# A change to a kernel

A Trainium2 kernel in raw Bass. Each change is traced through the code before it is run; then its result is given, and at the end why.

## The inputs

From the reference program:

~~~python
D_MODEL = 1024
BATCH = 1
SEQ = 2048
DEPTH = 1
DEC_BATCH = 1
DEC_SEQ = 32
PAST_LEN = 128
CHUNK = 64
QBLK = 128
MIX_WIDTH = D_MODEL
MLA_HEADS = 8
MLA_NOPE = 64
MLA_ROPE = 32
MLA_V = 64
Q_LORA = 384
KV_LORA = 256
ROPE_BASE = 10000.0
MLA_OUT = MLA_HEADS * MLA_V
MLA_IN = Q_LORA + KV_LORA + MLA_ROPE
MLA_SCALE = (MLA_NOPE + MLA_ROPE) ** -0.5
RWKV_HEADS = 8
RWKV_N = 64
RWKV_DIM = RWKV_HEADS * RWKV_N
DECAY_LORA = 64
AAA_LORA = 64
GATE_LORA = 128
RWKV_IN = 3 * RWKV_DIM + DECAY_LORA + AAA_LORA + GATE_LORA
IN_WIDTH = MLA_IN + RWKV_IN
N_GROUPS = 4
EXPERTS_PER_GROUP = 8
N_EXPERTS = N_GROUPS * EXPERTS_PER_GROUP
TOP_K = 2
D_EXPERT = 256
MOE_BLK = 256
LN_EPS = 1e-5
RMS_EPS = 1e-6
GN_EPS = 64e-5
NEG_INF = -1e30
DN_ALPHA = (2 * DEPTH) ** 0.25
DN_BETA = (8 * DEPTH) ** -0.25
kernel_name = "hybrid_mla_rwkv7_hmoe_stream_step"
F32 = jnp.float32
~~~

The reference program's inputs, by name, type and shape:

~~~text
x_prompt: float32 [1, 2048, 1024]
x_sample: float32 [1, 32, 1024]
cache_ckv: float32 [1, 1, 128, 256]
cache_kpe: float32 [1, 1, 128, 32]
state_wkv: float32 [1, 1, 8, 64, 64]
state_shift: float32 [1, 1, 1792]
w_in: float32 [1, 1024, 2464]
q_norm_g: float32 [1, 384]
kv_norm_g: float32 [1, 256]
w_uq: float32 [1, 384, 8, 96]
w_ukv: float32 [1, 256, 8, 128]
mu_shift: float32 [1, 1792]
w0: float32 [1, 512]
w2: float32 [1, 64, 512]
a0: float32 [1, 512]
a2: float32 [1, 64, 512]
g2: float32 [1, 128, 512]
k_k: float32 [1, 512]
k_a: float32 [1, 512]
r_k: float32 [1, 8, 64]
lnx_g: float32 [1, 512]
lnx_b: float32 [1, 512]
w_o: float32 [1, 1024, 1024]
ln1_g: float32 [1, 1024]
ln1_b: float32 [1, 1024]
w_gr: float32 [1, 1024, 4]
b_gr: float32 [1, 4]
w_er: float32 [1, 1024, 32]
b_er: float32 [1, 32]
w_eg: float32 [1, 32, 1024, 256]
w_eu: float32 [1, 32, 1024, 256]
w_ed: float32 [1, 32, 256, 1024]
ln2_g: float32 [1, 1024]
ln2_b: float32 [1, 1024]
~~~

## The kernel

This version passes the check below. Parts that the changes do not touch are left out, as marked.

~~~python
from contextlib import ExitStack
import numpy as np
import concourse.bass as bass
from concourse import mybir
F32 = mybir.dt.float32
I32 = mybir.dt.int32
ALU = mybir.AluOpType
ACT = mybir.ActivationFunctionType
AX = mybir.AxisListType
P = 128
D = 1024
SEQ, DEC, PAST = 2048, 32, 128
NT = SEQ // P + 1
TOK = NT * P
H = 8
NOPE, ROPE, VD = 64, 32, 64
QK = NOPE + ROPE
QL, KVL = 384, 256
CQ, CKV = QL // P, KVL // P
# ... lines 20 to 26 left out
NBLK = (ASSIGN + NE * (P - 1)) // P
# ... lines 28 to 117 left out
class Steps:
    def __init__(self, nc, ctx, name, names=None):
        self.sem = ctx.enter_context(nc.semaphore(name))
        self.name, self.names, self.seen = name, STEPS.get(name, ()) if names is None else names, 0
        self.per = len(self.names)
    def mark(self, ins, name):
        assert self.names[self.seen] == name, (self.name, self.seen, name)
        self.seen += 1
        ins.then_inc(self.sem, 1)
# ... lines 127 to 129 left out
    def done(self, turn, name):
        return self.per * (turn + 1) + self.names.index(name) + 1
class Dmas:
    def __init__(self, nc, ctx, name, n, start=0):
        self.sem = ctx.enter_context(nc.semaphore(name))
        self.n, self.start = n, start
    def go(self, ins):
        ins.then_inc(self.sem, 16)
    def done(self, turn):
        return 16 * self.n * (turn + 1 + self.start)
class Turn:
# ... lines 141 to 149 left out
    def _wait(self, counts, name, turn):
        v = self.known.get((counts.sem.name, name, turn))
# ... lines 152 to 154 left out
    def do(self, ins, name):
        self.own.mark(ins, name)
        self.eng.wait_ge(self.own.sem, self.own.done(self.i, name))
    def mark(self, ins, name):
        self.own.mark(ins, name)
    def w(self, steps, name):
        self._wait(steps, name, 0)
    def w0(self, steps, name):
        self._wait(steps, name, -1)
    def next_done(self, steps, name):
        self._wait(steps, name, 1)
# ... lines 166 to 204 left out
def layered(eng, count, stages, order):
    for _, _, steps, _ in stages:
        if steps is not None:
            eng.sem_inc(steps.sem, steps.per)
# ... lines 209 to 211 left out
        for letter, lag, steps, body in stages:
# ... lines 213 to 235 left out
def mixer(nc, io, scr):
    with ExitStack() as ctx:
        def sb(name, shape, dt=F32):
            return ctx.enter_context(nc.sbuf_tensor("mx_" + name, shape, dt))
        bank = [ctx.enter_context(nc.psum_tensor(f"mx_bank{b}", [P, 512], F32)) for b in range(8)]
# ... lines 241 to 247 left out
        ident = sb("ident", [P, P])
# ... lines 249 to 298 left out
        S = sb("S", [P, 4, VD])
# ... lines 300 to 313 left out
        ten, vec, act, pol = B["tensor"], B["vector"], B["scalar"], B["gpsimd"]
        oten, ovec, oact = (Steps(nc, ctx, "heads_" + n) for n in ("tensor", "vector", "scalar"))
        consts = Dmas(nc, ctx, "mx_consts", 13)
        w_part = [ctx.enter_context(nc.semaphore(f"mx_w_part{k}")) for k in range(5)]
        setup = ctx.enter_context(nc.semaphore("mx_setup"))
        passed = ctx.enter_context(nc.semaphore("mx_passed"))
        first_x, first_xT = (ctx.enter_context(nc.semaphore("mx_first_" + n)) for n in ("x", "xT"))
        biases = ctx.enter_context(nc.semaphore("mx_biases"))
# ... lines 322 to 339 left out
        def _(sp):
# ... lines 341 to 394 left out
            def rwkv(t):
                t.ahead((vec, "state_in", -1), (vec, "state", 0))
                i = t.i if isinstance(t.i, int) else sp.snap(t.i)
# ... lines 398 to 405 left out
            def heads_out(t):
                t.ahead((ovec, "gated", 0))
                col = bass.ds(t.i * P if isinstance(t.i, int) else sp.snap(t.i * P), P)
                yield
                t.w(ovec, "gated")
                rwkv_out.go(sp.dma_start(scr["rwT"].rearrange("(c p) n -> p c n", p=P)[:, :, col], ys[:]))
            layered(sp, NT, (("a", 0, None, project), ("b", 1, None, rwkv), ("c", 2, None, heads_out)), "abcabcaba")
            for d in (mla_out, rwkv_out, edge_out, state_out):
                sp.wait_ge(d.sem, d.done(NT - 1))
            sp.wait_ge(x_in.sem, x_in.done(NT + 1))
        @block.gpsimd
        def _(g):
# ... lines 418 to 420 left out
            g.wait_ge(consts.sem, consts.done(0))
# ... lines 422 to 442 left out
        def _(a):
            a.wait_ge(consts.sem, consts.done(0))
            a.activation(negh[:], par[:, 20:28], ACT.Copy, scale=0.5).then_inc(biases, 1)
            a.activation(mu1[:], mu, ACT.Copy, scale=-1.0, bias=1.0).then_inc(biases, 1)
            a.activation(own2[:, 0, :], lev0, ACT.Copy).then_inc(biases, 1)
            a.activation(own2[:, 1, :], incl, ACT.Copy).then_inc(biases, 1)
            a.activation(kah[:, 0, :], kac, ACT.Copy, scale=0.5).then_inc(biases, 1)
            a.activation(kah[:, 1, :], kac, ACT.Copy, scale=-0.5, bias=1.0).then_inc(biases, 1)
            a.wait_ge(biases, 6)
            a.wait_ge(setup, 5)
            for k in range(2):
                a.wait_ge(first_x, k + 1)
                a.activation(xT[:, 4 * k:4 * k + 4, :], b4[k], ACT.Copy).then_inc(first_xT, 1)
            def project(t):
# ... lines 457 to 467 left out
                for k, b, c0, c1 in GROUPS:
                    t.w(aten, f"pr_proj{k}")
                    t.mark(a.activation(pr[:, c0:c1, 1:P + 1], b4[b][:, 0:c1 - c0, :], ACT.Copy), f"pr{k}")
# ... lines 471 to 473 left out
                a.activation(edge[:, 0, :], pr[:, :, DEC], ACT.Copy)
                t.mark(a.activation(edge[:, 1, :], pr[:, :, P], ACT.Copy), "edges")
# ... lines 476 to 478 left out
                t.mark(a.activation(qn[:], b4[2], ACT.Copy), "q_nope")
                yield
                for k in range(2):
                    t.w(aten, f"x_transposed{k}")
                    t.mark(a.activation(xT[:, 4 * k:4 * k + 4, :], b4[k], ACT.Copy), f"xT{k}")
                    yield
                t.w(aten, "ckv_tokens")
                t.mark(a.activation(ckt[:], bank[2][:, 0:KVL + ROPE], ACT.Copy), "ckv_tokens")
            def rwkv(t):
# ... lines 488 to 490 left out
                def own(name, c0, c1):
                    for c in range(c0, c1):
                        ins = a.activation(u[:, c, :], pr[:, c, 1:P + 1], ACT.Copy, scale=mu1[:, c:c + 1])
# ... lines 494 to 535 left out
                t.mark(a.activation(gg[:], b4[6], ACT.Copy), "g_out")
                yield
                t.w(ten, "v_tokens")
                t.mark(a.activation(vt[:], b8[4], ACT.Copy), "v_tokens")
                yield
                t.w(ten, "b_tokens")
                t.mark(a.activation(bt[:], b8[7], ACT.Copy), "b_tokens")
                yield
                t.w(ten, "k_tokens")
                t.mark(a.activation(kt[:], b8[4], ACT.Copy), "k_tokens")
                yield
                for c in range(2):
                    t.w(ten, f"G{c}")
                    t.mark(a.activation(Gs[:, 4 * c:4 * c + 4, :], b8[4][:, 0:4, :], ACT.Copy), f"G{c}")
                    yield
                    t.w(ten, f"SA{c}")
                    t.mark(a.activation(SA[:, 4 * c:4 * c + 4, :], b8[5][:, 0:4, :], ACT.Copy), f"SA{c}")
# ... lines 553 to 556 left out
                t.mark(a.activation(ys[:], b4[7], ACT.Copy), "y")
                yield
                t.mark(a.activation(gk[:], gg[:], ACT.Copy), "g_kept")
# ... lines 560 to 572 left out
        def _(pe):
            pe.wait_ge(consts.sem, consts.done(0))
# ... lines 575 to 581 left out
            def transposed(k):
                for c in range(4):
                    ins = pe.transpose(b4[k][:, c, :], x[:, (4 * k + c) * P:(4 * k + c + 1) * P], ident[:, :])
                return ins
            pe.wait_ge(x_in.sem, x_in.done(0))
# ... lines 587 to 589 left out
            def project(t):
                first_tile = isinstance(t.i, int) and t.i == 0
# ... lines 592 to 600 left out
                for c in range(CKV):
# ... lines 602 to 609 left out
                for c in range(CKV):
                    ins = pe.matmul(b4[3][:, 3, :], rmsw[:, 1, :], sq5[:, CQ + c, :], start=(c == 0), stop=(c == CKV - 1))
# ... lines 612 to 647 left out
                for c in range(CKV):
                    pe.transpose(bank[2][:, c * P:(c + 1) * P], ckv[:, c, :], ident[:, :])
                t.mark(pe.transpose(bank[2][:, KVL:KVL + ROPE], kpe[:], ident[0:32, 0:32]), "ckv_tokens")
            heads = [(q, r, slice(64 * r, 64 * r + 64)) for q in range(4) for r in range(2)]
            blocks = [(4 * c + q, q, slice(64 * c, 64 * c + 64), hs) for c in range(2) for q, _, hs in heads]
            def by_halves(dst, w, src):
                pe.sem_inc(passed, 1)
                for r in range(2):
                    hs = slice(64 * r, 64 * r + 64)
# ... lines 657 to 669 left out
            def rwkv(t):
                def G(c):
                    pe.sem_inc(passed, 1)
                    for q in range(4):
                        k = 4 * c + q
                        for start in (True, False):
                            for r in range(2):
                                hs = slice(64 * r, 64 * r + 64)
# ... lines 678 to 689 left out
                def state_add(c):
                    pe.sem_inc(passed, 1)
                    for q in range(4):
                        k = 4 * c + q
                        for start in (True, False):
                            for r in range(2):
                                hs = slice(64 * r, 64 * r + 64)
# ... lines 697 to 702 left out
                def y(c):
                    for q in range(4):
                        k = 4 * c + q
                        for part in range(3):
                            for r in range(2):
                                hs = slice(64 * r, 64 * r + 64)
# ... lines 709 to 823 left out
        def _(v):
            v.wait_ge(consts.sem, consts.done(0))
            v.wait_ge(biases, 6)
            v.wait_ge(setup, 5)
            def project(t):
# ... lines 829 to 844 left out
                for c in range(CKV):
# ... lines 846 to 976 left out
                t.w(oact, "y_gain")
                do(v.tensor_tensor(ys[:], ys[:], bon[:], ALU.add), "y_bonus")
                t.w(act, "g_kept")
                do(v.tensor_tensor(ys[:], ys[:], gk[:], ALU.mult), "gated")
            layered(v, NT, (("a", 0, avec, project), ("b", 1, vec, rwkv), ("c", 2, ovec, heads_out)), VEC_ORDER)
def transposed_out(scr):
    return scr["attn"].rearrange("t n -> (t n)").rearrange("(n t) -> n t", t=TOK)
def attention(nc, io, scr):
    KT = SEQ // P + 2
    attnT = transposed_out(scr)
    AHEAD, SB, TB = 4, 5, 2
    LAG = 3
    NP, NPT = 4, 14
    BURST = 3
    def groups(j):
        if j == NT - 1:
            return [(KT - 2, 2, DEC)]
        return [(k, min(4, j + 1 - k), P) for k in range(0, j + 1, 4)]
    chunks = [(j, h, g) for j in range(NT) for h in range(2) for g in range(len(groups(j)))]
    count = len(chunks)
    place = {c: n for n, c in enumerate(chunks)}
    def width(n):
        j, h, g = chunks[n]
        k0, k, last = groups(j)[g]
        return (k - 1) * P + last, g == len(groups(j)) - 1 and j < NT - 1
# ... lines 1002 to 1018 stand in the diff
        for n in range(steps):
            names += ahead(n + AHEAD) if n + AHEAD < count else []
            names += before(n) + (at(n) if n < count else []) + after(n)
        return names
    def none(n):
        return []
    def pv_names(n):
        first = sum(share.get(m, 0) for m in range(n))
        out = []
# ... lines 1028 to 1034 stand in the diff
    def sum_names(n):
        if n < LAG - 1 or n - LAG + 1 >= count or not ends(n - LAG + 1):
            return []
# ... lines 1038 to 1051 stand in the diff
            return ctx.enter_context(nc.sbuf_tensor("at_" + name, shape, dt))
        bank = [ctx.enter_context(nc.psum_tensor(f"at_bank{b}", [P, 512], F32)) for b in range(8)]
        ident = sb("ident", [P, P])
        lat = sb("lat", [P, CKV, KT * P])
        kT = [sb(f"kT{h}", [P, KT * P]) for h in range(2)]
        qT = [sb(f"qT{h}", [P, TOK]) for h in range(2)]
        w = sb("w", [P, CKV, 4 * 64])
        vals = sb("vals", [P, KT, P])
# ... lines 1060 to 1063 left out
        total = sb("total", [P, 1])
        rec = sb("rec", [P, 1])
        ones = sb("ones", [P, 64])
        wide = sb("wide", [P, 2, 64])
        recb = sb("recb", [P, P])
        zero = sb("zero", [P, 64])
        PQ = sb("PQ", [P, NP, 4 * P])
        PT = sb("PT", [P, NPT, 4, P])
# ... lines 1072 to 1078 stand in the diff
        o_out = Dmas(nc, ctx, "at_o_out", 1, 1)
# ... lines 1080 to 1099 stand in the diff
                t.ahead((ten, "V4", -1), (ten, last_scores, -1))
                i = t.i if isinstance(t.i, int) else sp.snap(t.i)
                heads = [bass.ds(2 * t.i + h if isinstance(t.i, int) else sp.snap(t.i * 2 + h), 1) for h in range(2)]
                yield
                t.w0(ten, "V4")
                for h, one in enumerate(heads):
# ... lines 1106 to 1111 stand in the diff
                q_in.go(sp.dma_start(qT[1][64:P, :], q1[0:NOPE]))
                q_in.go(sp.dma_start(qT[1][32:64, :], q1[NOPE:QK]))
            def stores(t, woven_in):
                t.ahead((vec, last_out, 0))
                rows = bass.ds(t.i * P if isinstance(t.i, int) else sp.snap(t.i * P), P)
                yield
                t.w(vec, last_out)
                o_out.go(sp.dma_start(attnT[rows, :], o_sb[:].rearrange("p a n -> p (a n)")))
            woven(sp, turns, None, None, loads, stores, "abab")
            sp.wait_ge(o_out.sem, o_out.done(turns - 1))
        @block.gpsimd
        def _(g):
# ... lines 1124 to 1127 left out
            g.memset(kT[1][0:32, :], 0.0).then_inc(setup, 1)
            g.memset(qT[1][0:32, :], 0.0).then_inc(setup, 1)
            g.wait_ge(setup, 6)
            def turn(t):
                for n in range(count):
# ... lines 1133 to 1141 left out
        def _(a):
            a.wait_ge(setup, 6)
            def turn(t):
                for n in range(5):
                    t.w(ten, f"K{n}")
                    wd = min(512, KT * P - 512 * n)
                    a.activation(kT[0][0:NOPE, 512 * n:512 * n + wd], bank[n][0:NOPE, 0:wd], ACT.Copy)
                    t.mark(a.activation(kT[1][64:P, 512 * n:512 * n + wd], bank[n][64:P, 0:wd], ACT.Copy), f"K{n}")
                for n in range(steps + 1):
                    if n < count:
# ... lines 1152 to 1155 left out
                        if n >= NP:
                            t.w(ten, f"PT{n - NP}")
                        bias = nms[:, j, h:h + 1]
                        b = bank[n % SB]
                        full = wd - 64 if corner else wd
                        ins = a.activation(PQ[:, n % NP, 0:full], b[:, 0:full], ACT.Exp, bias=bias, scale=SCALE,
                                           accum_out=sums[:, j, h, 1 + gi:2 + gi])
                        if corner:
# ... lines 1164 to 1171 stand in the diff
                        else:
                            t.w0(vec, last_out)
                        t.mark(a.activation(recb[:], bank[7][:, P:2 * P], ACT.Copy), f"rec{j}")
# ... lines 1175 to 1181 stand in the diff
                k0 = groups(j)[gi][0]
                wd, _ = width(n)
                if n >= SB:
                    t.w(act, f"exp{n - SB}")
                t.mark(pe.matmul(bank[n % SB][:, 0:wd], qT[h][keys(h), j * P:(j + 1) * P],
                                 kT[h][keys(h), k0 * P:k0 * P + wd], start=True, stop=True), f"S{n}")
            def transposes(t, n):
                wd, corner = width(n)
                t.w(act, f"exp{n}")
                if n >= TB:
                    t.w(vec, f"PT{n - TB}")
                if corner:
                    t.w(pol, f"corner{n}")
                for c in range(0, wd, P):
                    rows = min(P, wd - c)
                    ins = pe.transpose(bank[SB + n % TB][0:rows, c:c + P], PQ[:, n % NP, c:c + rows], ident[:, :])
                t.mark(ins, f"PT{n}")
            def values(t):
                for j in range(NT):
                    gs = groups(j)
                    for gi, (k0, k, last) in enumerate(gs):
# ... lines 1203 to 1217 stand in the diff
                            yield
            def row_rec(t, j):
                t.w(vec, f"rec_wide{j}_1")
                t.mark(pe.transpose(bank[7][:, P:2 * P], wide[:].rearrange("p a n -> p (a n)"), ident[:, :]), f"recT{j}")
            def turn(t):
                t.arrived(w_in)
                t.w0(vec, last_out)
# ... lines 1225 to 1230 stand in the diff
                    t.mark(ins, f"K{n}")
                for n in range(5):
                    b = bank[5 + n % 3]
                    if n >= 3:
                        t.w(vec, f"V{n - 3}")
                    for k in range(4 * n, min(4 * n + 4, KT)):
                        for c in range(CKV):
                            ins = pe.matmul(b[:, (k % 4) * P:(k % 4 + 1) * P], lat[:, c, k * P:(k + 1) * P],
                                            w[:, c, P:2 * P], start=(c == 0), stop=(c == CKV - 1))
# ... lines 1240 to 1245 stand in the diff
                v = values(t)
                for n in range(steps):
                    if n + AHEAD < count:
# ... lines 1249 to 1256 stand in the diff
                    pass
            engine_loop(pe, ten, turns, turn)
        @block.vector
        def _(v):
            v.wait_ge(setup, 6)
            def maxima(t, n):
                j, h, gi = chunks[n]
                wd, corner = width(n)
                t.w(ten, f"S{n}")
                b = bank[n % SB]
# ... lines 1267 to 1276 left out
            def row_sum(t, n):
                j, h, gi = chunks[n]
                t.w(act, f"exp{n}")
                t.do(v.tensor_reduce(total[:], sums[:, j, h, 0:2 + gi], AX.X, ALU.add), f"sum{j}_{h}")
                t.do(v.reciprocal(rec[:], total[:]), f"sum_rec{j}_{h}")
                if h == 0:
                    if j > 0:
                        t.w(ten, f"recT{j - 1}")
                    else:
                        t.w0(ten, f"recT{NT - 1}")
                t.mark(v.tensor_scalar(wide[:, h, :], ones[:], rec[:, 0:1], None, ALU.mult), f"rec_wide{j}_{h}")
            def output(t, j):
# ... lines 1289 to 1295 stand in the diff
                    k = min(4, KT - 4 * n)
                    t.mark(v.tensor_copy(vals[:, 4 * n:4 * n + k, :],
                                         bank[5 + n % 3][:, 0:k * P].rearrange("p (a n) -> p a n", a=k)), f"V{n}")
                for n in range(AHEAD):
                    maxima(t, n)
                for n in range(steps + 1):
                    if n + AHEAD < count:
# ... lines 1303 to 1310 stand in the diff
                            j, _, g = chunks[n - NPT]
                            t.w(ten, f"PV{j}_{g}")
                        wd, _ = width(n)
                        full, rest = wd // P, wd % P
                        b = bank[SB + n % TB]
                        ins = v.tensor_copy(PT[:, n % NPT, 0:full, :], b[:, 0:full * P].rearrange("p (a n) -> p a n", a=full))
                        if rest:
# ... lines 1318 to 1320 left out
def router(nc, io, scr, keep):
    for name, shape in (("acc", (TOK + P, D)), ("hx", (TOK + P, D)), ("pairs", ((NBLK + 2) * P, 2))):
        scr[name] = nc.dram_tensor("scr_" + name, shape, F32, kind=_SCRATCH_KIND).ap()
    attnT = transposed_out(scr)
    oh, gate, lgs = keep["onehot"], keep["gate"], keep["logits"]
    with ExitStack() as ctx:
        def sb(name, shape, dt=F32):
            return ctx.enter_context(nc.sbuf_tensor("ro_" + name, shape, dt))
        bank = [ctx.enter_context(nc.psum_tensor(f"ro_bank{b}", [P, 512], F32)) for b in range(8)]
# ... lines 1330 to 1332 left out
        rows = sb("rows", [P, 2, D])
        small = sb("small", [P, NR + NG + EPG])
        bias, prio4, prio8 = small[:, 0:NR], small[:, NR:NR + NG], small[:, NR + NG:]
        ident = sb("ident", [P, P])
# ... lines 1337 to 1359 left out
        chosen = ctx.enter_context(nc.semaphore("ro_chosen"))
        exps = ctx.enter_context(nc.semaphore("ro_exps"))
        consts = Dmas(nc, ctx, "ro_consts", 7)
        at_in = Dmas(nc, ctx, "ro_at_in", 1)
        mix_in = Dmas(nc, ctx, "ro_mix_in", 1)
        x_in = Dmas(nc, ctx, "ro_x_in", 1)
        h_out = Dmas(nc, ctx, "ro_h_out", 1, 1)
        acc_out = Dmas(nc, ctx, "ro_acc_out", 1, 1)
        blank_out = Dmas(nc, ctx, "ro_blank_out", 2)
        blanked = ctx.enter_context(nc.semaphore("ro_blanked"))
        block = ctx.enter_context(nc.Block())
        @block.sync
        def _(sp):
            for dst, src, k in ((w_o, io["w_o"], KC), (w_r, io["w_r"], KC)):
                sp.dma_start(dst[:], src.rearrange("p (a n) -> p a n", a=k)).then_inc(consts.sem, 16)
            sp.dma_start(rows[:], io["ln1"].rearrange("(o a) n -> o a n", o=1).to_broadcast([P, 2, D])).then_inc(consts.sem, 16)
            sp.dma_start(small[:], io["small"].to_broadcast([P, NR + NG + EPG])).then_inc(consts.sem, 16)
            sp.dma_start(ident[:], io["ident"]).then_inc(consts.sem, 16)
# ... lines 1378 to 1382 left out
            for name in ("hx", "acc"):
                blank_out.go(sp.dma_start(scr[name][TOK:TOK + P, :], blank[:]))
            def tile(t):
                static = isinstance(t.i, int)
                return (bass.ds(t.i * P if static else sp.snap(t.i * P), P), bass.ds(t.i if static else sp.snap(t.i), 1))
            def proj(t, woven_in):
# ... lines 1389 to 1392 left out
                mix_in.go(sp.dma_start(mix_r[:], scr["rwT"].rearrange("(c p) n -> p c n", p=P)[:, :, col]))
# ... lines 1394 to 1397 left out
            def route(t, woven_in):
# ... lines 1399 to 1402 left out
                h_out.go(sp.dma_start(scr["hx"][col, :], h[:]))
                t.w(bact, "scaled")
                acc_out.go(sp.dma_start(scr["acc"][col, :], ha[:]))
            woven(sp, NT, None, None, proj, route, "abab")
            sp.wait_ge(h_out.sem, h_out.done(NT - 1))
            sp.wait_ge(acc_out.sem, acc_out.done(NT - 1))
            sp.wait_ge(blank_out.sem, blank_out.done(0))
        @block.gpsimd
        def _(g):
            g.memset(blank[:], 0.0).then_inc(blanked, 1)
            g.wait_ge(consts.sem, consts.done(0))
            def proj(t, woven_in):
# ... lines 1415 to 1418 left out
                t.mark(g.tensor_tensor(h[:], n[:], rows[:, 1, :], ALU.add), "h")
# ... lines 1420 to 1422 left out
        def _(a):
            a.wait_ge(consts.sem, consts.done(0))
# ... lines 1425 to 1431 left out
            def route(t, woven_in):
                t.w(apol, "h")
                t.left(acc_out)
                t.mark(a.activation(ha[:], h[:], ACT.Copy, scale=ALPHA), "scaled")
                for k in range(2):
                    t.w(bten, f"h_T{k}")
                    t.mark(a.activation(hT[:, 4 * k:4 * k + 4, :], b4[3 + k], ACT.Copy), f"h_T{k}")
# ... lines 1439 to 1445 left out
        def _(pe):
            pe.wait_ge(consts.sem, consts.done(0))
            def half(b, mix, k0, start):
                for k in range(4):
                    ins = pe.matmul(bank[1 + b][:, :], mix[:, k, :], w_o[:, k0 + k, b * 512:(b + 1) * 512],
# ... lines 1451 to 1462 left out
            def route(t, woven_in):
                t.w(apol, "h")
                for k in range(2):
                    for c in range(4):
                        ins = pe.transpose(b4[3 + k][:, c, :], h[:, (4 * k + c) * P:(4 * k + c + 1) * P], ident[:, :])
# ... lines 1468 to 1476 left out
        def _(v):
            v.wait_ge(consts.sem, consts.done(0))
            def proj(t, woven_in):
# ... lines 1480 to 1482 left out
                for b in range(2):
                    s = slice(b * 512, b * 512 + 512)
# ... lines 1485 to 1497 left out
                do(v.tensor_tensor(n[:], n[:], rows[:, 0, :], ALU.mult), "gain")
# ... lines 1499 to 1504 left out
            v.wait_ge(bvec.sem, bvec.done(NT - 1, "logits"))
            count = [0]
            def do(ins):
                count[0] += 1
                ins.then_inc(chosen, 1)
                v.wait_ge(chosen, count[0])
# ... lines 1511 to 1514 left out
            top, first, prob, gap, egap, share = (one[:, k, :] for k in range(6))
# ... lines 1516 to 1537 left out
            assert count[0] == ROUTE_GAP, count[0]
            v.wait_ge(exps, 2)
            do(v.tensor_scalar(share, egap, 1.0, None, ALU.add))
            do(v.reciprocal(share, share))
            tt(share, share, prob, ALU.mult)
            do(v.tensor_copy(gate[:, 0:NT], share))
            tt(gate[:, NT:2 * NT], egap, share, ALU.mult)
# ... lines 1545 to 1550 left out
def dispatch(nc, io, scr, keep):
    oh = keep["onehot"]
    table = scr["pairs"]
    row_gate = oh[:, 0:NBLK]
    with ExitStack() as ctx:
        def sb(name, shape, dt=F32):
            return ctx.enter_context(nc.sbuf_tensor("di_" + name, shape, dt))
# ... lines 1558 to 1562 left out
        cols = sb("cols", [P, 3, NT])
        cst = sb("cst", [P, 3, P])
        ident = cst[:, 0, :]
        both = sb("both", [P, NT * NE])
# ... lines 1567 to 1582 left out
        vec = ctx.enter_context(nc.semaphore("di_vec"))
        consts = ctx.enter_context(nc.semaphore("di_consts"))
        cleared = ctx.enter_context(nc.semaphore("di_cleared"))
        scattered = ctx.enter_context(nc.semaphore("di_scattered"))
        tok_in = ctx.enter_context(nc.semaphore("di_tok_in"))
        counted = ctx.enter_context(nc.semaphore("di_counted"))
        turned = ctx.enter_context(nc.semaphore("di_turned"))
# ... lines 1590 to 1593 left out
        def _(sp):
            sp.dma_start(nums[:], io["nums"].to_broadcast([P, KB + NBLK])).then_inc(consts, 16)
            sp.dma_start(cols[:], io["cols"].rearrange("p (a n) -> p a n", a=3)).then_inc(consts, 16)
# ... lines 1597 to 1611 left out
        def _(pe):
# ... lines 1613 to 1619 left out
            for k in range(2):
                ins = pe.transpose(ps[:, k * NBLK:(k + 1) * NBLK], tok[:, :, k], ident[0:NBLK, 0:NBLK])
            ins.then_inc(turned, 1)
        @block.vector
        def _(v):
# ... lines 1625 to 1638 left out
            do(v.tensor_copy(pair[:, :, 0].rearrange("p (s t) -> p s t", s=2), bm(cols[:, 0, :], 2)))
# ... lines 1640 to 1658 left out
            do(v.tensor_tensor(dest[:], dest[:], bm(cols[:, 1, :], 2), ALU.add))
            do(v.tensor_scalar(dest[:, 1, NT - 1:NT], dest[:, 1, NT - 1:NT], cols[:, 2, 0:1], None, ALU.add))
# ... lines 1661 to 1675 left out
            v.wait_ge(turned, 1)
            do(v.tensor_copy(keep["tokens"][:], ps[:, 0:NBLK]))
            do(v.tensor_copy(row_gate, ps[:, NBLK:2 * NBLK]))
def experts(nc, io, scr, keep):
    with ExitStack() as ctx:
        def sb(name, shape, dt=F32):
            return ctx.enter_context(nc.sbuf_tensor("ex_" + name, shape, dt))
        FC = FE // P
        bank = [ctx.enter_context(nc.psum_tensor(f"ex_bank{b}", [P, 512], F32)) for b in range(8)]
        b4 = [b[:, :].rearrange("p (a n) -> p a n", a=4) for b in bank]
        ident = sb("ident", [P, P])
# ... lines 1687 to 1691 left out
        started = ctx.enter_context(nc.semaphore("ex_started"))
# ... lines 1693 to 1700 left out
        const = Dmas(nc, ctx, "ex_const", 1)
        w_in = [Dmas(nc, ctx, f"ex_w_in{s}", 3, 1) for s in range(SLOTS)]
        ready = ctx.enter_context(nc.semaphore("ex_weights_ready"))
        x_in = [Dmas(nc, ctx, f"ex_x_in{s}", 1) for s in range(2)]
        y_add = [Dmas(nc, ctx, f"ex_y_add{s}", 1) for s in range(2)]
# ... lines 1706 to 1708 left out
        def _(sp):
            sp.dma_start(ident[:], io["ident"]).then_inc(const.sem, 16)
# ... lines 1711 to 1725 left out
            for s in range(SLOTS - 2, SLOTS):
                sp.wait_ge(w_in[s].sem, w_in[s].done(NE // SLOTS - 1))
                sp.sem_inc(ready, 1)
        @block.gpsimd
        def _(g):
# ... lines 1731 to 1734 left out
            def gathers(t):
                for s in range(2):
# ... lines 1737 to 1739 left out
                    x_in[s].go(g.indirect_dma_start(x[s][:], None, scr["hx"],
# ... lines 1741 to 1745 left out
            def add(t, s):
                if s == 1:
                    t.arrived(y_add[0])
                elif not (isinstance(t.i, int) and t.i == 0):
# ... lines 1750 to 1753 left out
                y_add[s].go(g.indirect_dma_start(scr["acc"], bass.IndirectOffsetOnAxis(ap=dest[s][:, 0:1], axis=0),
# ... lines 1755 to 1773 left out
            for s in range(2):
                g.wait_ge(y_add[s].sem, y_add[s].done(turns - 1))
        @block.scalar
        def _(a):
            def up(t, woven_in):
                for s in range(2):
                    for k in range(2):
                        t.w(aten, f"x_T{s}{k}")
                        t.mark(a.activation(xT[s][:, 4 * k:4 * k + 4, :], b4[2 * s + k], ACT.Copy), f"x_T{s}{k}")
# ... lines 1783 to 1788 left out
            def down(t, woven_in):
                for s in range(2):
                    t.w(bten, f"h_T{s}")
                    t.mark(a.activation(hT[s][:], b4[2][:, 0:FC, :], ACT.Copy), f"h_T{s}")
# ... lines 1793 to 1799 left out
                    a.activation(y[s][:, 0:512], bank[6][:, :], ACT.Copy, scale=gcol[s][:, 0:1])
                    t.mark(a.activation(y[s][:, 512:D], bank[7][:, :], ACT.Copy, scale=gcol[s][:, 0:1]), f"y{s}")
# ... lines 1802 to 1804 left out
        def _(pe):
# ... lines 1806 to 1808 left out
            def up(t, woven_in):
# ... lines 1810 to 1812 left out
                for s in range(2):
# ... lines 1814 to 1819 left out
                    for k in range(2):
                        for c in range(4):
                            ins = pe.transpose(b4[2 * s + k][:, c, :], xv[:, 4 * k + c, :], ident[:, :])
# ... lines 1823 to 1835 left out
            def down(t, woven_in):
                slots = [bass.ds(value("slot", t, s, SLOTS - 1), 1) for s in range(2)]
                yield
                for s in range(2):
# ... lines 1840 to 1842 left out
                    for m in range(FC):
                        ins = pe.transpose(b4[2][:, m, :], hid[s][:, m:FE:FC], ident[:, :])
# ... lines 1845 to 1868 left out
def combine(nc, io, scr, keep):
    NB = 4
    with ExitStack() as ctx:
        def sb(name, shape, dt=F32):
            return ctx.enter_context(nc.sbuf_tensor("co_" + name, shape, dt))
        rows = sb("rows", [P, 2, D])
# ... lines 1875 to 1879 left out
        rows_in = ctx.enter_context(nc.semaphore("co_rows_in"))
        eps_in = ctx.enter_context(nc.semaphore("co_eps_in"))
        r_in = [ctx.enter_context(nc.semaphore(f"co_r_in{k}")) for k in range(NB)]
        o_out = [ctx.enter_context(nc.semaphore(f"co_o_out{k}")) for k in range(NB)]
        halves, stats, rooted, inverted, centred, gained, done = (
            ctx.enter_context(nc.semaphore("co_" + name)) for name in
            ("halves", "stats", "rooted", "inverted", "centred", "gained", "done"))
        block = ctx.enter_context(nc.Block())
        def store(eng, t):
            eng.wait_ge(done, t + 1)
            eng.dma_start(io["y_out"][t * P:(t + 1) * P, :], o[t % NB][:]).then_inc(o_out[t % NB], 16)
        @block.sync
        def _(sp):
            sp.dma_start(eps[:], io["eps"]).then_inc(eps_in, 16)
            for t in range(NT):
# ... lines 1895 to 1897 left out
                sp.dma_start(r[k][:], scr["acc"][t * P:(t + 1) * P, :]).then_inc(r_in[k], 16)
        @block.vector
        def _(v):
# ... lines 1901 to 1910 left out
            def apply(t):
# ... lines 1912 to 1921 left out
                v.scalar_tensor_tensor(out=o[k][:], in0=o[k][:], scalar=rstd[k][:, 0:1], in1=rows[:, 1, :], op0=ALU.mult,
                                       op1=ALU.add).then_inc(done, 1)
# ... lines 1924 to 1930 left out
        def _(a):
            ln2 = io["ln2"].rearrange("(o a) n -> o a n", o=1).to_broadcast([P, 2, D])
            a.dma_start(rows[:], ln2).then_inc(rows_in, 16)
            a.wait_ge(eps_in, 16)
            for t in range(NT):
                k = t % NB
                a.wait_ge(stats, t + 1)
                if t >= NB:
                    a.wait_ge(done, t - NB + 1)
# ... lines 1940 to 1962 left out
    both = np.stack([np.concatenate([cos, cos], -1), np.concatenate([-sin, sin], -1)], 2)
# ... lines 1964 to 1970 left out
def _layout(a):
# ... lines 1972 to 1974 left out
    def rows(m):
# ... lines 1976 to 2019 left out
    before = (np.arange(P)[:, None] < np.arange(P)[None, :]).astype(f)
# ... lines 2021 to 2032 left out
def program(nc, io, scr):
    mixer(nc, io, scr)
    attention(nc, io, scr)
    with ExitStack() as ctx:
        def kept(name, cols, dt=F32):
            return ctx.enter_context(nc.sbuf_tensor("kept_" + name, [P, cols], dt))
        keep = dict(onehot=kept("onehot", 2 * NT * NE), gate=kept("gate", 2 * NT), logits=kept("logits", NT * NR),
                    rows=kept("rows", 2 * NT, I32), tokens=kept("tokens", NBLK, I32),
# ... lines 2041 to 2046 left out
_SCRATCH = dict(kpeT=(ROPE, TOK), ckvT=(KVL, TOK), qT=(H, QK, TOK), rwT=(512, TOK), attn=(TOK, 512), h=(TOK, D),
# ... lines 2048 to 2050 left out
_SCRATCH_KIND = "Internal"
# ... lines 2052 to 2059 left out
def kernel(**inputs):
# ... lines 2061 to 2063 left out
    io, arrays = {}, {}
    for name, a in _layout(inputs).items():
        arrays["in_" + name] = np.ascontiguousarray(a)
        io[name] = nc.dram_tensor("in_" + name, a.shape, mybir.dt.from_np(a.dtype), kind="ExternalInput").ap()
    for name, shape in _OUTS.items():
        io[name] = nc.dram_tensor("out_" + name, shape, F32, kind="ExternalOutput").ap()
    scr = {name: nc.dram_tensor("scr_" + name, shape, F32, kind=_SCRATCH_KIND).ap() for name, shape in _SCRATCH.items()}
    program(nc, io, scr)
    return _outputs(_run(nc, [arrays], core_ids=[0]).results[0])
~~~

## The check

Each version is built for the chip and then run in the instruction-level simulator with its race detector on. The run must end, and the outputs must be finite and agree with the reference within bounds. A version can fail by a data race, a semaphore race, a deadlock, NaN or inf, wrong values, a read of memory that it has not written, or a refusal by the build. The simulator fills memory that was never written with NaN and refuses most reads of bytes that still belong to an earlier tile.

## Change 1, to the kernel above

~~~diff
--- before.py
+++ after.py
@@ -1002,17 +1002,22 @@
     def ends(n):
         return n == count - 1 or chunks[n + 1][:2] != chunks[n][:2]
     pairs = [(j, g, s) for j in range(NT) for g in range(len(groups(j))) for s in range(groups(j)[g][1])]
-    share, row_end = {}, {}
-    step, free = 0, 0
+    share, row_end, turned = {}, {}, {}
+    step, free = 0, {}
     for i, (j, g, s) in enumerate(pairs):
-        step = max(step, place[j, 1, g] + LAG, free)
+        step = max(step, place[j, 1, g] + LAG, free.get(j - 2, 0))
         while share.get(step, 0) == BURST:
             step += 1
         share[step] = share.get(step, 0) + 1
         if i + 1 == len(pairs) or pairs[i + 1][0] != j:
+            while step in row_end:
+                step += 1
+            if step not in share:
+                share[step] = 0
             row_end[step] = j
-            free = step + 2
-    steps = max(max(share) + 1, count)
+            turned[step + 1] = j
+            free[j] = step + 3
+    steps = max(max(share) + 2, count)
     last_use = {n: max(m for m in range(count) if m % NP == n % NP) for n in range(NP)}
     def in_order(ahead, before, at, after):
         names = [x for n in range(min(AHEAD, count)) for x in ahead(n)]
@@ -1028,7 +1033,7 @@
         for j, g, s in pairs[first:first + share.get(n, 0)]:
             if s == groups(j)[g][1] - 1:
                 out.append(f"PV{j}_{g}")
-        return out + ([f"recT{row_end[n]}"] if n in row_end else [])
+        return out + ([f"recT{turned[n]}"] if n in turned else [])
     def max_names(n):
         j, h, g = chunks[n]
         return [f"max{n}"] + ([f"rowmax{j}_{h}", f"negmax{j}_{h}"] if ends(n) else [])
@@ -1038,14 +1043,14 @@
         j, h, g = chunks[n - LAG + 1]
         return [f"sum{j}_{h}", f"sum_rec{j}_{h}", f"rec_wide{j}_{h}"]
     def out_names(n):
-        return [f"out_{row_end[n - 1]}"] if n - 1 in row_end else []
+        return [f"out_{turned[n - 1]}"] if n - 1 in turned else []
     KV = [f"K{n}" for n in range(5)]
     VV = [f"V{n}" for n in range(5)]
     ten_names = KV + VV + in_order(lambda n: [f"S{n}"], pv_names, lambda n: [f"PT{n}"], none)
     vec_names = VV + in_order(max_names, lambda n: sum_names(n) + out_names(n), lambda n: [f"PT{n}"], none)
     vec_names += out_names(steps)
     act_names = KV + [x for n in range(steps + 1) for x in
-                      ([f"exp{n}"] if n < count else []) + ([f"rec{row_end[n - 1]}"] if n - 1 in row_end else [])]
+                      ([f"exp{n}"] if n < count else []) + ([f"rec{turned[n - 1]}"] if n - 1 in turned else [])]
     pol_names = [f"corner{n}" for n in range(count) if width(n)[1]]
     with ExitStack() as ctx:
         def sb(name, shape, dt=F32):
@@ -1072,7 +1077,8 @@
         o_sb = sb("o_sb", [P, NT, P])
         ten, vec, act, pol = (Steps(nc, ctx, "attention_" + n, names) for n, names in (
             ("tensor", ten_names), ("vector", vec_names), ("scalar", act_names), ("gpsimd", pol_names)))
-        latents = Dmas(nc, ctx, "at_latents", 10)
+        latents = Dmas(nc, ctx, "at_latents", 7)
+        lat_in = [ctx.enter_context(nc.semaphore(f"at_lat_in{k}")) for k in range(5)]
         setup = ctx.enter_context(nc.semaphore("at_setup"))
         w_in = Dmas(nc, ctx, "at_w_in", 2 * CKV)
         q_in = Dmas(nc, ctx, "at_q_in", 3)
@@ -1080,20 +1086,25 @@
         block = ctx.enter_context(nc.Block())
         turns = H // 2
         last_out = f"out_{NT - 1}"
+        def summed(j):
+            return bank[7][:, 2 * P * (j % 2):2 * P * (j % 2) + P]
         def keys(h):
             return slice(0, QK) if h == 0 else slice(0, P)
         @block.sync
         def _(sp):
             n = SEQ
             lt = scr["ckvT"].rearrange("(c p) n -> p c n", p=P)
-            sp.dma_start(lat[:, :, 0:n], lt[:, :, 0:n]).then_inc(latents.sem, 16)
-            sp.dma_start(lat[:, :, n:n + P], io["past_ckvT"].rearrange("p (c n) -> p c n", c=CKV)).then_inc(latents.sem, 16)
-            sp.dma_start(lat[:, :, n + P:n + 2 * P], lt[:, :, n:n + P]).then_inc(latents.sem, 16)
-            for h, r in ((0, slice(NOPE, QK)), (1, slice(32, 64))):
-                sp.dma_start(kT[h][r, 0:n], scr["kpeT"][:, 0:n]).then_inc(latents.sem, 16)
-                sp.dma_start(kT[h][r, n:n + P], io["past_kpeT"]).then_inc(latents.sem, 16)
-                sp.dma_start(kT[h][r, n + P:n + 2 * P], scr["kpeT"][:, n:n + P]).then_inc(latents.sem, 16)
-            sp.dma_start(ident[:], io["ident"]).then_inc(latents.sem, 16)
+            def first_loads():
+                for k in range(4):
+                    cols = slice(512 * k, 512 * k + 512)
+                    sp.dma_start(lat[:, :, cols], lt[:, :, cols]).then_inc(lat_in[k], 16)
+                sp.dma_start(lat[:, :, n:n + P], io["past_ckvT"].rearrange("p (c n) -> p c n", c=CKV)).then_inc(lat_in[4], 16)
+                sp.dma_start(lat[:, :, n + P:n + 2 * P], lt[:, :, n:n + P]).then_inc(lat_in[4], 16)
+                for h, r in ((0, slice(NOPE, QK)), (1, slice(32, 64))):
+                    sp.dma_start(kT[h][r, 0:n], scr["kpeT"][:, 0:n]).then_inc(latents.sem, 16)
+                    sp.dma_start(kT[h][r, n:n + P], io["past_kpeT"]).then_inc(latents.sem, 16)
+                    sp.dma_start(kT[h][r, n + P:n + 2 * P], scr["kpeT"][:, n:n + P]).then_inc(latents.sem, 16)
+                sp.dma_start(ident[:], io["ident"]).then_inc(latents.sem, 16)
             sp.sem_inc(o_out.sem, 16)
             last_scores = f"S{count - 1}"
             def loads(t, woven_in):
@@ -1106,6 +1117,8 @@
                     for c in range(CKV):
                         w_in.go(sp.dma_start(w[:, c, :].rearrange("p (k h n) -> p k h n", k=2, h=2)[:, :, h, :],
                                              io["w_ukv"][one][:, :, c * P:(c + 1) * P].rearrange("a p (k n) -> p (a k) n", k=2)))
+                if isinstance(t.i, int):
+                    first_loads()
                 t.w0(ten, last_scores)
                 q0, q1 = (scr["qT"][x].rearrange("a d n -> d (a n)") for x in heads)
                 q_in.go(sp.dma_start(qT[0][0:QK, :], q0))
@@ -1164,8 +1177,8 @@
                             ins = a.activation(PQ[64:P, n % NP, full:wd], b[64:P, full:wd], ACT.Exp, bias=bias[64:P],
                                                scale=SCALE, accum_out=sums[64:P, j, h, 0:1])
                         t.mark(ins, f"exp{n}")
-                    if n - 1 in row_end:
-                        j = row_end[n - 1]
+                    if n - 1 in turned:
+                        j = turned[n - 1]
                         t.w(ten, f"recT{j}")
                         if j > 0:
                             t.w(vec, f"out_{j - 1}")
@@ -1175,7 +1188,6 @@
             engine_loop(a, act, turns, turn)
         @block.tensor
         def _(pe):
-            pe.wait_ge(latents.sem, latents.done(0))
             pe.wait_ge(setup, 6)
             def scores(t, n):
                 j, h, gi = chunks[n]
@@ -1203,15 +1215,15 @@
                         m0, m1 = place[j, 0, gi], place[j, 1, gi]
                         t.w(vec, f"PT{m1}")
                         if gi == 0:
-                            if j > 0:
-                                t.w(vec, f"out_{j - 1}")
+                            if j > 1:
+                                t.w(vec, f"out_{j - 2}")
                             else:
-                                t.w0(vec, last_out)
+                                t.w0(vec, f"out_{NT - 1 - (NT - 1 - j) % 2}")
                         for s in range(k):
                             rows = last if s == k - 1 else P
                             end = gi == len(gs) - 1 and s == k - 1
                             for h, m in ((0, m0), (1, m1)):
-                                ins = pe.matmul(bank[7][64 * h:64 * h + 64, 0:P], vals[0:rows, k0 + s, 64 * h:64 * h + 64],
+                                ins = pe.matmul(summed(j)[64 * h:64 * h + 64], vals[0:rows, k0 + s, 64 * h:64 * h + 64],
                                                 PT[0:rows, m % NPT, s, :], start=(gi == 0 and s == 0), stop=end)
                             if s == k - 1:
                                 t.mark(ins, f"PV{j}_{gi}")
@@ -1225,6 +1237,7 @@
                 t.w0(act, f"exp{count - 1}")
                 for n in range(5):
                     wd = min(512, KT * P - 512 * n)
+                    pe.wait_ge(lat_in[n], 16 if n < 4 else 32)
                     for c in range(CKV):
                         ins = pe.matmul(bank[n][:, 0:wd], w[:, c, 0:P], lat[:, c, 512 * n:512 * n + wd],
                                         start=(c == 0), stop=(c == CKV - 1))
@@ -1240,6 +1253,7 @@
                     t.mark(ins, f"V{n}")
                 t.w(act, "K4")
                 t.w(vec, "V4")
+                pe.wait_ge(latents.sem, latents.done(0))
                 t.arrived(q_in)
                 for n in range(AHEAD):
                     scores(t, n)
@@ -1249,8 +1263,8 @@
                         scores(t, n + AHEAD)
                     for _ in range(share.get(n, 0)):
                         next(v)
-                    if n in row_end:
-                        row_rec(t, row_end[n])
+                    if n in turned:
+                        row_rec(t, turned[n])
                     if n < count:
                         transposes(t, n)
                 for _ in v:
@@ -1289,7 +1303,7 @@
                 t.w(act, f"rec{j}")
                 if j == 0:
                     t.left(o_out)
-                t.mark(v.tensor_tensor(o_sb[:, j, :], bank[7][:, 0:P], recb[:], ALU.mult), f"out_{j}")
+                t.mark(v.tensor_tensor(o_sb[:, j, :], summed(j), recb[:], ALU.mult), f"out_{j}")
             def turn(t):
                 for n in range(5):
                     t.w(ten, f"V{n}")
@@ -1303,8 +1317,8 @@
                         maxima(t, n + AHEAD)
                     if sum_names(n):
                         row_sum(t, n - LAG + 1)
-                    if n - 1 in row_end:
-                        output(t, row_end[n - 1])
+                    if n - 1 in turned:
+                        output(t, turned[n - 1])
                     if n < count:
                         t.w(ten, f"PT{n}")
                         if n >= NPT:
~~~

### Trace

1. The hunks in order.
   - Scheduler: adds `turned` and makes `free` a per-row dict. `recT` moves to the step after `row_end`, and `steps` becomes max(share)+2.
   - Name lists for tensor, vector and scalar switch to `turned`.
   - `latents` drops from 10 to 7 DMAs, with five new semaphores `lat_in`.
   - `summed(j)` places PV in bank 7, columns 0:128 (even j) or 256:384 (odd j). `recT` stays in 128:256.
   - The latent loads are split and moved into `loads`, under `isinstance(t.i, int)`.
   - Scalar's `rec` follows `turned`.
   - Tensor: the initial latents wait is removed, PV waits `out_{j-2}`, `lat_in` is waited per K block, and `latents` is waited after V4.
   - Vector: `output` reads `summed(j)` and follows `turned`.

2. Chunks. Rows 0-3 have one group, 4-7 two, 8-11 three, 12-15 four and row 16 one, so count = 2*(4+8+12+16+1) = 82. The ends `place[j,1,g]` start 1, 3, 5, 7, then 10-11, 14-15, and finish 76-79 and 81.

3. Schedule by hand.
   - Row 0: step 4, turned 5, free[0]=7.
   - Row 1: step 6 (two pairs), turned 7, free 9.
   - Row 2: step 8 (three pairs), turned 9.
   - Row 3: steps 10-11, turned 12.
   - Row 4: 13-14, turned 15.
   - Row 8: 30-32, turned 33.
   - Row 15: 79-84, turned 85.
   - Row 16: step 84. This is already in `row_end`, so the step becomes 85, share[85]=0 and turned[86]=16.
   - `steps` = 85+2 = 87. Tensor covers 86; vector and scalar run to 87 and reach out_16 and rec16.

   The two pairs of row 16 and the last of row 15 give share[84]=3, so `next(v)` and `pv_names` agree. The names match the emitted order: PV, then recT, then PT.

4. Could the later recT deadlock with `row_sum`, which waits `recT{j - 1}` for h=0? Vector does row_sum(j+1, 0) at step e+2.
   - For j=0 that is vector step 4, against recT0 at tensor step 5. Reaching it needs PT2 and exp4, both available.
   - Row 3: vector 11 against 12.
   - Row 6: 23 against 24.
   - Row 15: vector 82 against 85. By vector 82 every PT through 81 is done, and the row 16 values need out_14 from vector step 77.

   No cycle appears in the printed waits.

5. PT slots: `t.w(ten, f"PV{j}_{g}")` for chunk n-14. Row 12's first chunk is 48 and vector reaches it at 62, while PV12_0 comes at tensor step 56. Row 13's chunk 59 is wanted at 73 and PV13_3 is at 67. These close.

6. Do the accumulation bits survive a shared bank? The Trainium skill's PSUM page says `first_mm` clears the bits of the whole bank in the written quadrants, so a recT in mid-row would ruin a sum. Row 1 runs at 6 with recT0 at 5; row 2 at 8 with recT1 at 7; row 7 starts at 25 with recT6 at 24. Row 16 starts at 84 after row 15's last matmul on the same queue, and has finished before recT15 at 85. No recT falls inside an open group.

7. Latent loads. Semaphores `lat_in[0..3]` reach 16 and `lat_in[4]` reaches 32 by two DMAs, matching `16 if n < 4 else 32`. The `latents` total is 3+3+1 = 7. The V products read `lat` only after all five waits. The rope rows of kT (64:96 and 32:64) are disjoint from scalar's K writes (0:64 and 64:128), and are read by scores only after `latents.done(0)`. `ident` is first used after that too. Whether a later turn also has an integer `t.i` for `loads` depends on `woven`, whose lines are left out. A single early peel gives one load.

8. Cross-turn parity: `out_{NT - 1 - (NT - 1 - j) % 2}` gives out_16 for j=0 and out_15 for j=1, the last users of each half. This closes for the halves.

9. Who protects columns 128:256 of bank 7? Writer: `pe.transpose(bank[7][:, P:2 * P], wide...)`, guarded only by `t.w(vec, f"rec_wide{j}_1")`. Reader: `a.activation(recb[:], bank[7][:, P:2 * P], ACT.Copy)`. Before the change, row j's PV waited out_{j-1}, which follows rec{j-1}, so recT{j} came after the read of recT{j-1}. That wait is now out_{j-2}.
   Does something else order rec0 before recT1?
   - rec_wide1_1 is made by row_sum for chunk 3, at vector step 5. out_0, the vector instruction that waits rec0, is at step 6. So rec_wide1_1 does not imply rec0. row_sum(1,0) waits recT0, not rec0.
   - Row 1's PV at tensor step 6 waits PT3 and, as j=1, the previous turn's out_15.
   - transposes(6) waits exp6, PT4 and possibly corner6. scores(11) at step 7 waits exp6. In scalar's order exp6 comes just before rec0 (step 6: `exp6`, then `turned[5]`), so exp6 does not cover rec0 either.
   - PT4 is vector step 4.

   Nothing orders recT1's write after rec0's read of the same bytes.

10. Is it only row 1? Row 2: rec_wide2_1 is at vector step 7, out_1 at step 8, and recT2 at tensor 9. scores(13) waits exp8, which again precedes rec1. The hole repeats. For row 5 it closes: rec_wide5_1 is at vector 17, after out_4 at 16.

11. Bank 7 as a whole: row 1's PV at step 6 writes columns 256:384 while scalar's rec0 reads 128:256 and vector's out_0 reads 0:128, all partitions, with no wait between. The Trainium skill's PSUM page says two engines on one bank and quadrant collide even at disjoint columns. This is a second fault of the same kind, and it holds for most rows.

12. Weighing: names, counts, slots and loads close. The bank 7 pairs stay open from the first turn: PV1 against rec0 and out_0 (same bank), then recT1 against rec0 (same bytes). Both are missing orders in the wait graph itself, so a race detector should report them whatever the timing. The forecast is a data race on bank 7, before any wrong value could be compared.

Verdict before the run: it fails with a data race (chance of passing: 4 in 100).

### Result

The version failed with a data race.

~~~text
PsumBankConflict: PSUM bank conflict (core 0): Activation READ(at_bank7) and the earlier PE WRITE(at_bank7) both use PSUM bank 7, partitions 0-31, and nothing orders them: the earlier instruction is PE instruction #11439 and engine Activation is only synchronized with PE instructions through #11432.
Prior Instruction I-5053 :  PE Matmult out=[dt.float32@at_bank7_set+256:[[512, 64], [1, 128]]] in=[dt.float32@at_PT_set+1152:[[7168, 128], [1, 128]], dt.float32@at_vals_set+128:[[2304, 128], [1, 64]]] start_tensor_calc=False stop_tensor_calc=True tile_size=(128, 64) tile_position=(0, 0) 
Current Instruction I-4344 : ACT Activation wait:S[attention_vector]>=R[Activation_tmp_4341] out=[dt.float32@at_recb_set:[[128, 128], [1, 128]]] in=[dt.float32@at_bank7_set+128:[[512, 128], [1, 128]], 0, 1, 0] func=ActivationFunctionType.Copy  update:S[attention_scalar]++1
~~~

## Trying a fix

Step 11 found this. PE #11439 is row 1's second head-0 matmul (vals 128, PT slot 2, column 256). Activation's rec0 reads bank 7 from column 128, synchronized only through recT0, #11432. Step 9's hazard shares the cure: alternate whole banks, including recT.

~~~diff
--- before.py
+++ after.py
@@ -985,5 +985,5 @@
     KT = SEQ // P + 2
     attnT = transposed_out(scr)
-    AHEAD, SB, TB = 4, 5, 2
+    AHEAD, SB, TB = 4, 4, 2
     LAG = 3
     NP, NPT = 4, 14
@@ -1088,5 +1088,7 @@
         last_out = f"out_{NT - 1}"
         def summed(j):
-            return bank[7][:, 2 * P * (j % 2):2 * P * (j % 2) + P]
+            return bank[SB + TB + j % 2][:, 0:P]
+        def turned_rec(j):
+            return bank[SB + TB + j % 2][:, P:2 * P]
         def keys(h):
             return slice(0, QK) if h == 0 else slice(0, P)
@@ -1185,5 +1187,5 @@
                         else:
                             t.w0(vec, last_out)
-                        t.mark(a.activation(recb[:], bank[7][:, P:2 * P], ACT.Copy), f"rec{j}")
+                        t.mark(a.activation(recb[:], turned_rec(j), ACT.Copy), f"rec{j}")
             engine_loop(a, act, turns, turn)
         @block.tensor
@@ -1231,5 +1233,5 @@
             def row_rec(t, j):
                 t.w(vec, f"rec_wide{j}_1")
-                t.mark(pe.transpose(bank[7][:, P:2 * P], wide[:].rearrange("p a n -> p (a n)"), ident[:, :]), f"recT{j}")
+                t.mark(pe.transpose(turned_rec(j), wide[:].rearrange("p a n -> p (a n)"), ident[:, :]), f"recT{j}")
             def turn(t):
                 t.arrived(w_in)
~~~

Scores use banks 0-3, transposes 4-5, row sums and recT 6-7. Adjacent rows never share a bank, and `out_{j-2}` orders reuse. The new risk is `scores(n + 4)` waiting for `exp{n}`: its row maxima end by chunk n + 3, so no cycle appears, including while `row_sum` waits for recT. K4, V4 and `last_out` cover bank handovers. Left-out bank uses and repeated static loads remain the main risks, so a pass is likely. Chance of passing: 87 in 100.

The patched version passed the check.

The pass confirms the cure: neighbouring rows' sums and transposed reciprocals lie in separate banks and finish without deadlock; the patched version was not run on a chip. "Adjacent rows never share a bank" holds within a turn only: row 16 and the next turn's row 0 both use bank 6, ordered by `t.w0(vec, last_out)`. It gives up the fifth score bank, so `scores(n + 4)` waits for `exp{n}`, not `exp{n - 1}`. No other printed place needs mending.

## Why change 1 failed

The deciding rule is on the Trainium skill's PSUM page: two engines on one bank and quadrant collide even at disjoint columns. Moving odd rows' sums to other columns therefore separated the bytes, but not the engines' accesses to the bank. Before the change, PV's wait on `out_{j - 1}` protected the bank, because `output` itself waits for `rec{j - 1}`.

A chip could be harmed too: where the accesses overlap, that page gives an error and mostly wrong reads.

The trace in hindsight. The forecast was right. Step 11 decided it and holds; step 12 ranked it first. The schedule of steps 2 and 3, with 82 chunks and `steps` = 87, holds on a recount. The hazard of step 9, recT1 over the bytes that rec0 reads, was not what the message named. The patched version does not have it, since recT1 goes to bank 7 and rec0 reads bank 6. Step 7's single early peel rested on the left-out `woven` lines. The failing run left the deadlock and load doubts open; the patched version keeps the change's schedule and load lines and passed, in the simulator.

To carry over. When a wait is relaxed by one row because the data moved to another column range, check every other engine's use of that PSUM bank, including scratch columns that stayed single-buffered, against the waits that remain.
